# A change to a kernel

A Trainium2 kernel in raw Bass. Each change is traced through the code before it is run; then its result is given, and at the end why.

## The inputs

From the reference program:

~~~python
D_MODEL = 1024
BATCH = 1
SEQ = 512
DEPTH = 2
N_A = DEPTH // 2
N_B = DEPTH - N_A
HG_DK = 128
HG_HEADS = D_MODEL // HG_DK
HG_DV = D_MODEL // HG_HEADS
HG_WIDTH = HG_HEADS * HG_DK
HG_VWIDTH = HG_HEADS * HG_DV
HG_CHUNK = 64
ATT_HD = 64
ATT_QH = D_MODEL // ATT_HD
ATT_KVH = 4
ATT_G = ATT_QH // ATT_KVH
WINDOW = 128
FFN_HIDDEN = -(-8 * D_MODEL // (3 * 256)) * 256
PLE_DIM = 256
DEEPNORM_ALPHA = (2.0 * DEPTH) ** 0.25
DEEPNORM_BETA = (8.0 * DEPTH) ** -0.25
LN_EPS = 1e-5
RMS_EPS = 1e-6
kernel_name = 'yoco_hgrn2_swa_sink_alibi_deepnorm'
_drawn_inputs = setup_inputs
def setup_inputs(seed: int = 0) -> dict:
    key = jax.random.key(seed)
    ks = jax.random.split(key, 24)
    D = D_MODEL
    nrm = lambda k, shape, scale: jax.random.normal(k, shape, jnp.float32) * scale
    kvd = ATT_KVH * ATT_HD
    qd = ATT_QH * ATT_HD
    return {
        'x': nrm(ks[0], (BATCH, SEQ, D), 1.0),
        'p': nrm(ks[1], (DEPTH, BATCH, SEQ, PLE_DIM), 1.0),
        'a_w_in': jnp.concatenate([
            nrm(ks[2], (N_A, D, 2 * HG_WIDTH), D ** -0.5),
            nrm(ks[3], (N_A, D, HG_VWIDTH), D ** -0.5 * DEEPNORM_BETA),
            nrm(ks[4], (N_A, D, HG_VWIDTH), D ** -0.5)], axis=-1),
        'a_lower_bound': nrm(ks[5], (N_A + 1, HG_WIDTH), 0.5),
        'a_norm_gain': 1.0 + nrm(ks[6], (N_A, HG_DV), 0.05),
        'a_w_out': nrm(ks[7], (N_A, HG_VWIDTH, D), HG_VWIDTH ** -0.5 * DEEPNORM_BETA),
        'kv_w': jnp.concatenate([
            nrm(ks[8], (D, kvd), D ** -0.5),
            nrm(ks[9], (D, kvd), D ** -0.5 * DEEPNORM_BETA)], axis=-1),
        'kv_b': nrm(ks[10], (2 * kvd,), 0.02),
        'b_w_q': nrm(ks[11], (N_B, D, qd), D ** -0.5),
        'b_b_q': nrm(ks[12], (N_B, qd), 0.02),
        'b_sinks': nrm(ks[13], (N_B, ATT_QH), 1.0),
        'b_w_out': nrm(ks[14], (N_B, qd, D), qd ** -0.5 * DEEPNORM_BETA),
        'b_b_out': nrm(ks[15], (N_B, D), 0.02),
        'ffn_w_gate_up': nrm(ks[16], (DEPTH, D, 2 * FFN_HIDDEN), D ** -0.5),
        'ffn_w_down': nrm(ks[17], (DEPTH, FFN_HIDDEN, D), FFN_HIDDEN ** -0.5 * DEEPNORM_BETA),
        'ple_w_up': nrm(ks[18], (DEPTH, PLE_DIM, D), PLE_DIM ** -0.5 * DEEPNORM_BETA),
        'ple_w_gate': nrm(ks[19], (DEPTH, D, D), D ** -0.5),
        'ple_b_gate': nrm(ks[20], (DEPTH, D), 0.02),
        'ln_gain': 1.0 + nrm(ks[21], (DEPTH, 3, D), 0.05),
        'ln_bias': nrm(ks[22], (DEPTH, 3, D), 0.02),
    }
def setup_inputs(seed=0):
    import zlib
    import numpy as np
    out = dict(_drawn_inputs(seed))
    spreads = {}
    factors = {'a_lower_bound': 4.652,
     'a_norm_gain': 5.055,
     'kv_b': 8.0,
     'b_b_q': 64.0,
     'b_sinks': 7.24,
     'b_b_out': 4.05,
     'ple_b_gate': 27.74}
    for name, (base, spread) in spreads.items():
        noise = np.random.default_rng([zlib.crc32(name.encode()), seed]).standard_normal(out[name].shape)
        drawn = base * np.exp(spread * noise) if base else spread * noise
        out[name] = __import__('jax').numpy.asarray(drawn.astype(out[name].dtype))
    for name, factor in factors.items():
        out[name] = (out[name] * factor).astype(out[name].dtype)
    return out
~~~

## The kernel

This version passes the check below. Parts that the changes do not touch are left out, as marked.

~~~python
from contextlib import ExitStack
import concourse.bass as bass
from concourse import mybir
F32 = mybir.dt.float32
F32R = mybir.dt.float32r
BF16 = mybir.dt.bfloat16
U16 = mybir.dt.uint16
ALU = mybir.AluOpType
ACT = mybir.ActivationFunctionType
AX_X = mybir.AxisListType.X
P = 128
def yoco_trunk(nc, x_in, p_in, a_w_in, a_lb, a_gain, a_w_out, kv_w, kv_b, w_q, b_q, sinks, w_o, b_o,
               w_gu, w_dn, w_up, w_gate, b_gate, ln_g, ln_b, out):
    S, D = x_in.shape[1:]
    NT = D // P
    TT = S // P
    HEADS = NT
    KVD = kv_w.shape[1] // 2
    KVH, HD = 4, 64
# ... lines 20 to 28 left out
    LEVELS = P.bit_length() - 1
    FT = F // P
    PARTS = [8, 8, FT - 16]
# ... lines 32 to 37 left out
    R_HG = 0
    R_WO = R_HG + HEADS
    at = R_WO + NT // 4
# ... lines 41 to 56 left out
    M_HG, M_GU, M_AT = 0, [[8, 16, 24], [38, 46, 54]], 30
    with ExitStack() as ctx:
# ... lines 59 to 66 left out
        mid_hi = sb("mid_hi", [P, NT, S], F32R)
        mid_lo = sb("mid_lo", [P, NT, S], F32R)
# ... lines 69 to 77 left out
        vec = sb("vec", [P, 160])
        lbs = sb("lbs", [P, 3, HEADS])
# ... lines 80 to 87 left out
        q_t, f_t, k_raw, k_dec, q_dec, g_t = (carve(S) for _ in range(6))
# ... lines 89 to 93 left out
        tot = [f_t] + [carve(S >> l) for l in range(1, LEVELS + 1)]
        o_sq, o_row, o_rms, o_inv, o_n, o_g = (carve(S) for _ in range(6))
        eye_m = carve(S // 2).bitcast(BF16)
        lvl_m = [carve(S // 4).bitcast(BF16) for _ in range(LEVELS)]
# ... lines 98 to 120 left out
        C_LB = C_PG + LAYERS * NT
        C_NG = C_LB + 2 * NT
        N_ALL = C_NG + 1
# ... lines 124 to 135 left out
        mid_ready = sem("mid_ready")
        sq_r, sf_r, sn_r, sg_r, vt_r = (sem(n) for n in ("sig_q", "sig_f", "sig_n", "sig_g", "v_copied"))
        q_r, f_r, k_r, g_r = (sem(n) for n in ("q_ready", "forget_ready", "k_ready", "gate_ready"))
        kd0_r, kd_r, qd_r, tot_r = (sem(n) for n in ("kdec_begun", "kdec_ready", "qdec_ready", "totals"))
        pe_vtr, vrow_r, pe_diag, pe_lvl, a_r = (sem(n) for n in
# ... lines 141 to 143 left out
        osq_r, orow_r, pe_ms, rms_r, oinv_r, on_r, og_r, oh_r = (
# ... lines 145 to 162 left out
        def freed(r):
            return r - (HEADS - 1)
        def x_before(n):
            return NT + 2 * NT * n
        def half(hf):
            return slice(hf * HALF, (hf + 1) * HALF)
        def f32(ap):
            return ap.bitcast(F32)
# ... lines 171 to 178 left out
        def _(sp):
# ... lines 180 to 190 left out
            sp.dma_start(vec_rows[C_LB - N_A:C_NG - N_A, 1, :], a_lb.rearrange("l (t p) -> (l t) p", p=P)
                         ).then_inc(vecs_landed, 16)
            sp.dma_start(vec_rows[C_NG - N_A:N_ALL - N_A, 1, :], a_gain).then_inc(vecs_landed, 16)
            sp.dma_start(x_rows, x_in.rearrange("b (t p) d -> p (b t) d", p=P)).then_inc(rows_landed, 16)
            def load(r, par, u, src, kt):
                s = 2 * par + u
                if not (isinstance(r, int) and r == 0):
# ... lines 198 to 200 left out
            def tile_of(w, n, k0, kt):
                return w[k0 * P:(k0 + kt) * P, bass.ds(n, P)].rearrange("(k p) n -> p k n", p=P)
# ... lines 203 to 212 left out
            with sp.Fori(1, HEADS) as h:
                head_units(h)
            square(R_WO, a_w_out[0])
            for layer in range(LAYERS):
# ... lines 217 to 225 left out
                for part, n in enumerate(PARTS):
                    with sp.Fori(0, n // 2) as i:
# ... lines 228 to 248 left out
        def _(pool):
# ... lines 250 to 256 left out
            for l in range(LEVELS):
                pool.memset(lvl_m[l], 1.0).then_inc(masks, 1)
            pool.wait_ge(masks, 1 + LEVELS)
            pool.affine_select(out=eye_m, in_=eye_m, compare_op=ALU.not_equal, fill=1.0, base=0,
                               pattern=[[0, TT], [-1, P]], channel_multiplier=1).then_inc(masks, 1)
            for l in range(LEVELS):
# ... lines 263 to 265 left out
            pool.wait_ge(masks, 2 + 2 * LEVELS)
            for l in range(LEVELS):
# ... lines 268 to 270 left out
            def head(h):
                pool.wait_ge(k_r, h + 1)
                if not isinstance(h, int):
                    pool.wait_ge(pe_kt, h)
                    pool.wait_ge(st_r, 3 * h)
                for l in range(LEVELS):
                    if l == 0:
                        pool.wait_ge(f_r, h + 1)
                    else:
                        pool.wait_ge(tot_r, LEVELS * h + l)
                    pair = tot[l].rearrange("p (b two) -> p b two", two=2)
                    pool.tensor_tensor(tot[l + 1], pair[:, :, 0], pair[:, :, 1], ALU.mult).then_inc(tot_r, 1)
                    if l == 0:
                        pool.tensor_copy(k_dec, k_raw).then_inc(kd0_r, 1)
            head(0)
            with pool.Fori(1, HEADS) as h:
                head(h)
            def centre(n):
                for hf in range(2):
                    pool.wait_ge(mean_r, 2 * n + hf + 1)
                    for k in range(NT):
                        pool.tensor_tensor(x[:, k, half(hf)], x[:, k, half(hf)], mean[:, half(hf)], ALU.subtract
# ... lines 293 to 312 left out
        def _(act):
            def split_hi(r, par, kt):
                for u in range(2):
                    s = 2 * par + u
                    act.wait_ge(w_landed[s], 16 * (r + 1))
                    if kt > NT:
                        layer = R_PLE.index(r if r in R_PLE else r - 1)
                        act.wait_ge(up_landed[s], 16 * (2 * layer + r - R_PLE[layer] + 1))
                    if not (isinstance(r, int) and r == 0):
                        act.wait_ge(unit_done, 4 * r + 2 * par - 2)
                    act.activation(w_hi[:, s, 0:kt * P], w_raw[:, s, 0:kt * P], ACT.Copy).then_inc(w_hi_ready, 1)
            split_hi(0, 0, NT)
            act.wait_ge(lb_ready, 1)
            act.activation(lbs[:, 0, :], lbs[:, 2, :], ACT.Sigmoid).then_inc(lb_ready, 1)
            for k in range(NT):
                act.wait_ge(x_f32, k + 1)
                act.activation(x_hi[:, k, :], x[:, k, :], ACT.Copy).then_inc(x_hi_ready, 1)
            def embedding_hi(layer):
                for k in range(PT):
                    act.wait_ge(turned, 1 + NT + PT * layer + k + 1)
                    act.activation(pe_hi[:, k, :], bank[:, 4 + k, :], ACT.Copy).then_inc(p_hi_ready, 1)
            embedding_hi(0)
            def project(i):
                act.wait_ge(unit_done, 4 * i + 2)
                act.activation(s_q, bank[:, 0, :], ACT.Sigmoid).then_inc(sq_r, 1)
                act.activation(s_f, bank[:, 1, :], ACT.Sigmoid).then_inc(sf_r, 1)
                act.activation(s_n, bank[:, 1, :], ACT.Sigmoid, scale=-1.0).then_inc(sn_r, 1)
            def project_vg(i):
                act.wait_ge(unit_done, 4 * i + 4)
                act.activation(v_t, bank[:, 2, :], ACT.Copy).then_inc(vt_r, 1)
                act.activation(s_g, bank[:, 3, :], ACT.Sigmoid).then_inc(sg_r, 1)
            def keys(h):
                act.wait_ge(pe_kt, h + 1)
                act.activation(kd_row[:, :, :], bank[:, 6, 0:3 * P].rearrange("p (c k) -> p c k", c=3), ACT.Copy
                               ).then_inc(kt_r, 1)
            def readout(h):
                act.wait_ge(pe_o, h + 1)
                act.activation(o_sq, bank[:, 6, :], ACT.Square).then_inc(osq_r, 1)
                act.activation(o_row, bank[:, 6, :], ACT.Copy).then_inc(orow_r, 1)
                act.wait_ge(pe_ms, h + 1)
                act.activation(o_rms, bank[:, 7, :], ACT.Sqrt, bias=eps_rms).then_inc(rms_r, 1)
            def mixed(h):
                act.wait_ge(og_r, h + 1)
                act.activation(mid_hi[:, bass.ds(h, 1), :].rearrange("p a s -> p (a s)"), o_g, ACT.Copy
                               ).then_inc(oh_r, 1)
            eps_rms = vec[:, N_ALL:N_ALL + 1]
            split_hi(0, 1, NT)
# ... lines 360 to 367 stand in the diff
                project(i)
                keys(i - 1)
                readout(i - 1)
# ... lines 371 to 378 stand in the diff
            def squares(n, r, par):
                pp = 2 * r + par
                if pp == NT // 2 - 1:
                    act.activation(vec[0:1, N_ALL + 1 + n:N_ALL + 2 + n], eps_rms[0:1, :], ACT.Sqrt)
                for u in range(2 if pp < NT // 2 - 1 else 1):
                    j = 2 * pp + u
                    act.wait_ge(y_r, (NT + 1) * n + j + 1)
                    if pp == 1:
                        act.wait_ge(sumsq_r, 6 * n + 1)
                    elif pp > 1:
                        act.wait_ge(sumsq_r, 6 * n + 2 * pp - 2 + u)
                    act.activation(sq[u], x[:, j, :], ACT.Square).then_inc(sq_done, 1)
            def norm(n, take_half=None):
                def last_square(hf):
                    if take_half is not None:
                        take_half(hf)
                    act.wait_ge(y_r, (NT + 1) * n + NT + hf)
                    if hf == 0:
                        act.wait_ge(sumsq_r, 6 * n + 5)
                    act.activation(sq[1][:, half(hf)], x[:, NT - 1, half(hf)], ACT.Square).then_inc(sq_done, 1)
                def deviation(hf):
                    act.wait_ge(mean_r, 2 * n + hf + 1)
                    act.activation(mean_sq[:, half(hf)], mean[:, half(hf)], ACT.Square).then_inc(msq_r, 1)
                    act.wait_ge(var_r, 4 * n + 2 * hf + 2)
                    act.activation(rstd[:, half(hf)], var[:, half(hf)], ACT.Sqrt).then_inc(std_r, 1)
                def apply(hf, ks):
                    for k in ks:
                        c = NT * n + k
                        done = x_before(n) + NT * hf + k + 1
                        act.wait_ge(nrm_r, 2 * NT * n + NT * hf + k + 1)
                        act.activation(x[:, k, half(hf)], x[:, k, half(hf)], ACT.Identity,
                                       scale=vec[:, C_G + c:C_G + c + 1], bias=vec[:, C_B + c:C_B + c + 1]
                                       ).then_inc(x_f32, 1)
                        if n < 3 * LAYERS - 1:
                            act.wait_ge(x_f32, done)
                            act.activation(x_hi[:, k, half(hf)], x[:, k, half(hf)], ACT.Copy
                                           ).then_inc(x_hi_ready, 1)
                last_square(0)
                deviation(0)
                last_square(1)
                apply(0, range(3))
# ... lines 420 to 430 left out
            def hidden(layer, part, i, par):
# ... lines 432 to 436 left out
                act.activation(mid_hi[:, bass.ds(2 * i + par, 1), :].rearrange("p a s -> p (a s)"), hid[par],
# ... lines 438 to 444 left out
            def gate(layer, i, par):
# ... lines 446 to 448 left out
                for u in range(2):
# ... lines 450 to 454 left out
                    act.activation(act_t[u], bank[:, 2 * par + u, :], ACT.Sigmoid, bias=vec[:, c:c + 1]
                                   ).then_inc(gate_r, 1)
            rounds(R_WO, 2, NT, NT, lambda i, par: squares(0, i, par), begun=True)
            norm(0)
            for layer in range(LAYERS):
                if layer == 1:
# ... lines 461 to 463 left out
                    for u in range(2):
                        for side in range(2):
                            at_ = slice(HD * side, HD * side + HD)
                            ins = act.activation(k_pad[at_, 2 * u + side, WIN:], bank[at_, u, :], ACT.Identity,
                                                 bias=vec[at_, C_KV + u:C_KV + u + 1])
# ... lines 469 to 471 left out
                    for u in range(2):
                        act.activation(v_cols[:, u, :], bank[:, 2 + u, :], ACT.Identity,
                                       bias=vec[:, C_KV + 2 + u:C_KV + 3 + u]
                                       ).then_inc(bank_free[1] if u else v_w, 1)
                    for n in range(QH + 3):
# ... lines 477 to 494 left out
                        if n >= 3 and (n - 3) % 2 == 1:
                            t = (n - 3) // 2
                            act.wait_ge(pv_done, 2 * t + 2)
                            act.activation(mid_hi[:, t, :], bank[:, 6, :], ACT.Copy).then_inc(ohi_r, 1)
                    def project_out(i, par):
                        r = R_AO + i
                        for u in range(2):
# ... lines 502 to 507 left out
                            act.activation(act_t[u], bank[:, 2 * par + u, :], ACT.Identity,
                                           bias=vec[:, C_BO + j:C_BO + j + 1]).then_inc(biased, 1)
                        squares(3, i, par)
                    def project_last(hf):
                        if hf == 0:
                            act.wait_ge(y_r, (NT + 1) * 3 + NT - 2)
                        last_tile(act_t[1], hf, R_AO + 1, 3, ACT.Identity, vec[:, C_BO + NT - 1:C_BO + NT]
# ... lines 515 to 518 left out
                for part, n in enumerate(PARTS):
# ... lines 520 to 525 left out
                    with act.Fori(0, n // 2 - 1) as i:
                        gate_up(i, NT)
                    gate_up(n // 2 - 1, n)
                    last = part == len(PARTS) - 1
                    rounds(R_DN[layer][part], 2, n, KMAX if last else NT,
                           lambda i, par: squares(3 * layer + 1, i, par) if last else None)
# ... lines 532 to 535 left out
                def gate_last(hf):
                    c = C_PG + NT * layer + NT - 1
                    last_tile(act_t[1], hf, R_PLE[layer] + 1, 3 * layer + 2, ACT.Sigmoid, vec[:, c:c + 1]
# ... lines 539 to 542 left out
        def _(dve):
            def split_lo(r, par, kt):
                for u in range(2):
                    s = 2 * par + u
                    dve.wait_ge(w_hi_ready, 4 * r + s + 1)
                    dve.tensor_tensor(w_lo[:, s, 0:kt * P], w_raw[:, s, 0:kt * P], f32(w_hi[:, s, 0:kt * P]),
                                      ALU.subtract).then_inc(w_lo_ready, 1)
            dve.memset(vec[:, N_ALL:N_ALL + 1], 1e-6)
            dve.wait_ge(turned, 1)
            dve.tensor_copy(vec[:, 0:N_A], bank[:, 4, 0:N_A])
            dve.tensor_copy(vec[:, N_A:N_ALL], bank[:, 4, P:P + N_ALL - N_A]).then_inc(turn_read, 1)
            dve.wait_ge(turn_read, 1)
            dve.tensor_tensor(lbs[:, 2, :], vec[:, C_LB:C_LB + NT], vec[:, C_LB + NT:C_LB + 2 * NT], ALU.subtract
                              ).then_inc(lb_ready, 1)
            for k in range(NT):
                dve.wait_ge(turned, 2 + k)
                dve.tensor_copy(x[:, k, :], bank[:, 4 + (k + 1) % 4, :]).then_inc(x_f32, 1)
                dve.wait_ge(x_hi_ready, k + 1)
                dve.tensor_tensor(x_lo[:, k, :], x[:, k, :], f32(x_hi[:, k, :]), ALU.subtract).then_inc(x_ready, 1)
            split_lo(0, 0, NT)
            dve.wait_ge(lb_ready, 2)
            dve.tensor_scalar(lbs[:, 1, :], lbs[:, 0, :], -1.0, 1.0, ALU.mult, ALU.add).then_inc(lb_ready, 1)
            def embedding_lo(layer):
                for k in range(PT):
                    dve.wait_ge(p_hi_ready, PT * layer + k + 1)
                    dve.tensor_tensor(pe_lo[:, k, :], bank[:, 4 + k, :], f32(pe_hi[:, k, :]), ALU.subtract
                                      ).then_inc(p_lo_ready, 1)
            embedding_lo(0)
            dve.memset(a_mat, 0.0).then_inc(a_r, 1)
            dve.wait_ge(lb_ready, 3)
            def project(i):
                dve.wait_ge(sq_r, i + 1)
                dve.scalar_tensor_tensor(q_t, bank[:, 0, :], QSCALE, s_q, ALU.mult, ALU.mult).then_inc(q_r, 1)
                dve.wait_ge(sf_r, i + 1)
                dve.tensor_scalar(f_t, s_f, lbs[:, 1, bass.ds(i, 1)], lbs[:, 0, bass.ds(i, 1)], ALU.mult, ALU.add
                                  ).then_inc(f_r, 1)
                dve.wait_ge(sn_r, i + 1)
                dve.tensor_scalar(k_raw, s_n, lbs[:, 1, bass.ds(i, 1)], None, ALU.mult).then_inc(k_r, 1)
            def gate_of(i):
                dve.wait_ge(sg_r, i + 1)
                dve.tensor_tensor(g_t, bank[:, 3, :], s_g, ALU.mult).then_inc(g_r, 1)
            def query(i):
# ... lines 585 to 591 stand in the diff
                dve.wait_ge(kd0_r, h + 1)
                for l in range(LEVELS):
                    dve.wait_ge(pe_lvl, LEVELS * h + l + 1)
                    dve.wait_ge(a_r, (LEVELS + 1) * h + l + 2)
                    if l:
                        dve.wait_ge(tot_r, LEVELS * h + l)
                        dve.wait_ge(kd_r, LEVELS * h + l)
                    dve.wait_ge(qd_r, (LEVELS + 1) * h + l + 1)
                    dve.tensor_tensor(second(q_dec, l), second(q_dec, l), totals(l, 0), ALU.mult).then_inc(qd_r, 1)
                    dve.tensor_tensor(first(k_dec, l), first(k_dec, l), totals(l, 1), ALU.mult).then_inc(kd_r, 1)
# ... lines 602 to 607 stand in the diff
                term = bank[:, 7, 0:3 * P].rearrange("p (c v) -> p c v", c=3)
                dve.tensor_copy(state[:, 0, :], term[:, 0, :]).then_inc(st_r, 1)
                for c in (1, 2):
# ... lines 611 to 654 stand in the diff
                us = range(2 if pp < NT // 2 - 1 else 1)
                dve.wait_ge(y_r, (NT + 1) * n + j + len(us))
                if pp == 0:
                    dve.tensor_tensor(sum_y, x[:, 0, :], x[:, 1, :], ALU.add).then_inc(sumy_r, 1)
                    dve.wait_ge(sq_done, (NT + 1) * n + 2)
                    dve.tensor_tensor(sum_sq, sq[0], sq[1], ALU.add).then_inc(sumsq_r, 1)
                else:
                    for u in us:
                        dve.wait_ge(sumy_r, 6 * n + 2 * pp - 1 + u)
                        dve.tensor_tensor(sum_y, sum_y, x[:, j + u, :], ALU.add).then_inc(sumy_r, 1)
                    for u in us:
                        dve.wait_ge(sq_done, (NT + 1) * n + j + u + 1)
                        dve.wait_ge(sumsq_r, 6 * n + 2 * pp - 1 + u)
                        dve.tensor_tensor(sum_sq, sum_sq, sq[u], ALU.add).then_inc(sumsq_r, 1)
            def free_bank(par):
                dve.engine_nop().then_inc(bank_free[par], 1)
            def norm(n, take_half):
                def moments(hf):
                    at_ = half(hf)
                    dve.wait_ge(stat_mm, 2 * n + hf + 1)
                    dve.tensor_copy(mean[:, at_], bank[:, 6 + hf, 0:HALF]).then_inc(mean_r, 1)
                    dve.wait_ge(msq_r, 2 * n + hf + 1)
                    dve.tensor_tensor(var[:, at_], bank[:, 6 + hf, HALF:S], mean_sq[:, at_], ALU.subtract
                                      ).then_inc(var_r, 1)
                    dve.wait_ge(var_r, 4 * n + 2 * hf + 1)
                    dve.tensor_scalar(var[:, at_], var[:, at_], 0.0, 1e-5, ALU.max, ALU.add).then_inc(var_r, 1)
                def invert(hf):
                    dve.wait_ge(std_r, 2 * n + hf + 1)
                    dve.reciprocal(rstd[:, half(hf)], rstd[:, half(hf)]).then_inc(rstd_r, 1)
                    dve.wait_ge(rstd_r, 2 * n + hf + 1)
                def low(hf, k):
                    if n < 3 * LAYERS - 1:
                        dve.wait_ge(x_hi_ready, x_before(n) + NT * hf + k + 1)
                        dve.tensor_tensor(x_lo[:, k, half(hf)], x[:, k, half(hf)], f32(x_hi[:, k, half(hf)]),
                                          ALU.subtract).then_inc(x_ready, 1)
                def scale(hf, k):
                    dve.wait_ge(cen_r, 2 * NT * n + NT * hf + k + 1)
                    dve.tensor_tensor(x[:, k, half(hf)], x[:, k, half(hf)], rstd[:, half(hf)], ALU.mult
                                      ).then_inc(nrm_r, 1)
                take_half(0)
                moments(0)
# ... lines 696 to 712 left out
            def rounds(r0, n, kt, next_kt, take, begun=False):
                for i in range(n):
                    if i or not begun:
                        split_lo(r0 + i, 1, kt)
                    take(i, 0)
                    if next_kt is not None or i < n - 1:
                        split_lo(r0 + i + 1, 0, kt if i < n - 1 else next_kt)
                    take(i, 1)
            def add_to_stream(n, r0, scale, final):
                def take(i, par):
                    r = r0 + i
                    for u in range(2):
# ... lines 725 to 728 left out
                        ins = dve.scalar_tensor_tensor(x[:, j, :], x[:, j, :], scale, bank[:, 2 * par + u, :],
                                                       ALU.mult, ALU.add)
# ... lines 731 to 739 left out
            def add_half(n, r, scale):
                def take(hf):
# ... lines 742 to 745 left out
                    at_ = x[:, NT - 1, half(hf)]
                    dve.scalar_tensor_tensor(at_, at_, scale, bank[:, 3 if hf == 0 else 0, 0:HALF],
                                             ALU.mult, ALU.add).then_inc(y_r, 1)
                return take
            def hidden(layer, part, i, par):
# ... lines 751 to 753 left out
                dve.tensor_tensor(hid[par], bank[:, 2 * par + 1, :], act_t[par], ALU.mult
                                  ).then_inc(bank_free[par], 1)
                dve.wait_ge(hhi_r[layer], n + 1)
                at_ = bass.ds(2 * i + par, 1)
                dve.tensor_tensor(mid_lo[:, at_, :].rearrange("p a s -> p (a s)"), hid[par],
                                  f32(mid_hi[:, at_, :]).rearrange("p a s -> p (a s)"), ALU.subtract
                                  ).then_inc(mid_ready, 1)
            rounds(R_WO, 2, NT, NT, add_to_stream(0, R_WO, ALPHA, True), begun=True)
            norm(0, add_half(0, R_WO + 1, ALPHA))
            for layer in range(LAYERS):
                if layer == 1:
                    split_lo(R_KV, 1, NT)
# ... lines 766 to 771 left out
                    split_lo(R_Q, 0, NT)
# ... lines 773 to 778 left out
                    def query_tile(j):
                        dve.wait_ge(unit_done, 4 * R_Q + j + 1)
                        dve.tensor_scalar(q_s[j % 2], bank[:, 7, :], vec[:, C_BQ + j:C_BQ + j + 1], ASCALE,
                                          ALU.add, ALU.mult).then_inc(q_ok, 1)
# ... lines 783 to 785 left out
                    for n in range(QH + 3):
                        b = n % 2
                        if n in SPLIT_AT:
                            split_lo(R_Q + SPLIT_AT[n] // 2, SPLIT_AT[n] % 2, NT)
                        if n < QH:
# ... lines 791 to 794 left out
                            dve.scalar_tensor_tensor(scores[b].rearrange("p b s -> p (b s)"), dist, -slope,
                                                     bank[:, 2 * b:2 * b + 2, :].rearrange("p a s -> p (a s)"),
                                                     ALU.mult, ALU.add).then_inc(sc_r, 1)
# ... lines 798 to 800 left out
                            dve.tensor_scalar(stat[:, b, 1, :], stat[:, b, 0, :], sink[:, n:n + 1], -1.0,
                                              ALU.max, ALU.mult).then_inc(nmx_r, 1)
# ... lines 803 to 808 left out
                        if 1 <= n <= QH:
# ... lines 810 to 814 left out
                            dve.reciprocal(stat[:, c, 4, :], stat[:, c, 3, :]).then_inc(rden_r, 1)
                            dve.wait_ge(rden_r, m + 1)
                            for blk in range(TT):
                                ins = dve.tensor_scalar(scores[c][:, blk, :], scores[c][:, blk, :],
                                                        stat[:, c, 4, blk:blk + 1], None, ALU.mult)
                            ins.then_inc(p_r, 1)
                        if n >= 3 and (n - 3) % 2 == 1:
                            t = (n - 3) // 2
                            dve.wait_ge(ohi_r, t + 1)
                            dve.tensor_tensor(mid_lo[:, t, :], bank[:, 6, :], f32(mid_hi[:, t, :]),
                                              ALU.subtract).then_inc(mid_ready, 1)
                        if n % 2 == 0 and n // 2 + 1 < NT:
                            query_tile(n // 2 + 1)
                    def project_out(i, par):
                        for u in range(2):
# ... lines 830 to 833 left out
                            dve.scalar_tensor_tensor(x[:, j, :], x[:, j, :], ALPHA, act_t[u], ALU.mult, ALU.add
# ... lines 835 to 838 left out
                    def project_last(hf):
                        dve.wait_ge(biased, NT + hf)
                        at_ = x[:, NT - 1, half(hf)]
                        dve.scalar_tensor_tensor(at_, at_, ALPHA, act_t[1][:, half(hf)], ALU.mult, ALU.add
# ... lines 843 to 846 left out
                for part, n in enumerate(PARTS):
                    r = R_GU[layer][part]
                    def gate_up(i, next_kt):
                        split_lo(r + i, 1, NT)
                        hidden(layer, part, i, 0)
                        split_lo(r + i + 1, 0, next_kt)
                        hidden(layer, part, i, 1)
                    with dve.Fori(0, n // 2 - 1) as i:
                        gate_up(i, NT)
                    gate_up(n // 2 - 1, n)
                    last = part == len(PARTS) - 1
                    rounds(R_DN[layer][part], 2, n, KMAX if last else NT,
                           add_to_stream(3 * layer + 1, R_DN[layer][part], ALPHA if part == 0 else 1.0, last))
                norm(3 * layer + 1, add_half(3 * layer + 1, R_DN[layer][-1] + 1, 1.0))
                def embed(i, par):
                    for u in range(2):
# ... lines 863 to 866 left out
                        ins = dve.tensor_tensor(hid[u], bank[:, 4 + u, :], act_t[u], ALU.mult)
# ... lines 868 to 873 left out
                    for u in range(2):
# ... lines 875 to 877 left out
                        dve.scalar_tensor_tensor(x[:, j, :], x[:, j, :], ALPHA, hid[u], ALU.mult, ALU.add
                                                 ).then_inc(y_r, 1)
                    sums(3 * layer + 2, i, par)
                def embed_last(hf):
                    dve.wait_ge(gate_r, (NT + 1) * layer + NT + hf)
                    dve.tensor_tensor(hid[1][:, half(hf)], bank[:, 5 if hf == 0 else 1, 0:HALF],
                                      act_t[1][:, half(hf)], ALU.mult).then_inc(up_r, 1)
                    dve.wait_ge(up_r, 3 * layer + 2 + hf)
                    at_ = x[:, NT - 1, half(hf)]
                    dve.scalar_tensor_tensor(at_, at_, ALPHA, hid[1][:, half(hf)], ALU.mult, ALU.add
# ... lines 888 to 895 left out
        def _(pe):
            def product(to, s, k, hi, lo, start, stop):
                cols = slice(k * P, (k + 1) * P)
# ... lines 899 to 901 left out
            def free(r, par, taken=None):
                if taken is not None:
                    pe.wait_ge(taken, r)
                elif not isinstance(r, int) or r > 0:
                    pe.wait_ge(bank_free[par], freed(r))
            def pair(r, par, kt, hi, lo, ready, base, also=None, taken=None, ks=None):
                for k in range(kt) if ks is None else ks:
                    if k == 0:
                        free(r, par, taken)
                    if ready is not None:
                        pe.wait_ge(ready, base + k + 1)
                    for u in range(2):
                        s = 2 * par + u
                        if k == 0:
                            pe.wait_ge(w_lo_ready, 4 * r + s + 1)
                        ins = product(bank[:, s, :], s, k, hi[:, k, :], lo[:, k, :], k == 0, k == kt - 1)
                        if k == kt - 1:
                            ins.then_inc(unit_done, 1)
                    if also is not None:
                        also(k)
# ... lines 922 to 937 left out
            def statistics(n, hf):
                at_, to = half(hf), bank[:, 6 + hf, :]
                pe.wait_ge(sumy_r, 6 * n + 6)
                pe.matmul(to[:, 0:HALF], ones_d[:, :], sum_y[:, at_], start=True, stop=False)
                pe.wait_ge(y_r, (NT + 1) * n + NT + hf)
                pe.matmul(to[:, 0:HALF], ones_d[:, :], x[:, NT - 1, at_], start=False, stop=True)
                pe.wait_ge(sumsq_r, 6 * n + 6)
                pe.matmul(to[:, HALF:S], ones_d[:, :], sum_sq[:, at_], start=True, stop=False)
                pe.wait_ge(sq_done, (NT + 1) * n + NT + hf)
                pe.matmul(to[:, HALF:S], ones_d[:, :], sq[1][:, at_], start=False, stop=True
                          ).then_inc(stat_mm, 1)
            def closing(r, kt, hi, lo, ready, base, n, up=False):
                whole = slice(0, S)
# ... lines 951 to 1002 left out
            def recur(h, step):
                if step == 1:
# ... lines 1005 to 1008 left out
                    pe.wait_ge(k_r, h + 1)
                    pe.wait_ge(q_r, h + 1)
                    for c in range(TT):
                        at_ = slice(c * P, (c + 1) * P)
                        ins = pe.matmul(bank[:, 7, at_], k_raw[:, at_], q_t[:, at_], start=True, stop=True)
                    ins.then_inc(pe_diag, 1)
                elif 2 <= step <= LEVELS + 1:
                    l = step - 2
                    pe.wait_ge(qd_r, (LEVELS + 1) * h + l + 1)
                    if l == 0:
                        pe.wait_ge(kd0_r, h + 1)
                    else:
                        pe.wait_ge(kd_r, LEVELS * h + l)
                    pe.wait_ge(a_r, (LEVELS + 1) * h + (l + 1 if l >= 2 else 1))
                    for c in range(TT):
                        at_ = slice(c * P, (c + 1) * P)
                        ins = pe.matmul(bank[:, 4 + l % 2, c * 64:(c + 1) * 64].rearrange(
                            "p (b r) -> p b r", r=1 << l), k_dec[:, at_], second(q_dec[:, at_], l),
                            start=True, stop=True)
                    ins.then_inc(pe_lvl, 1)
                elif step == LEVELS + 2:
                    pe.wait_ge(kd_r, LEVELS * h + LEVELS)
                    pe.wait_ge(vrow_r, h + 1)
                    for c in range(3):
                        ins = pe.transpose(bank[:, 6, c * P:(c + 1) * P], k_dec[:, c * P:(c + 1) * P], ident[:, :])
                    ins.then_inc(pe_kt, 1)
                elif step == LEVELS + 4:
                    pe.wait_ge(kt_r, h + 1)
                    pe.wait_ge(a_r, (LEVELS + 1) * h + 2)
                    for c in range(3):
                        ins = pe.matmul(bank[:, 7, c * P:(c + 1) * P], kd_row[:, c, :], v_row[:, c, :],
                                        start=True, stop=True)
                    ins.then_inc(pe_ds, 1)
                elif step == LEVELS + 6:
                    pe.wait_ge(a_r, (LEVELS + 1) * (h + 1) + 1)
                    pe.wait_ge(qd_r, (LEVELS + 1) * (h + 1))
                    pe.wait_ge(st_r, 3 * h + 3)
                    for c in range(TT):
                        at_ = slice(c * P, (c + 1) * P)
                        ins = pe.matmul(bank[:, 6, at_], v_row[:, c, :], a_mat[:, at_], start=True, stop=c == 0)
                        if c:
                            ins = pe.matmul(bank[:, 6, at_], state[:, c - 1, :], q_dec[:, at_],
                                            start=False, stop=True)
                    ins.then_inc(pe_o, 1)
                elif step == LEVELS + 7:
                    pe.wait_ge(osq_r, h + 1)
                    pe.matmul(bank[:, 7, :], ones_v[:, :], o_sq, start=True, stop=True).then_inc(pe_ms, 1)
            pair(0, 0, NT, x_hi, x_lo, x_ready, 0)
            pair(0, 1, NT, x_hi, x_lo, x_ready, 0)
            with pe.Fori(1, HEADS) as i:
                h = i - 1
# ... lines 1060 to 1067 stand in the diff
            def rounds(r0, n, kt, hi, lo, ready, base):
                if n:
                    with pe.Fori(r0, r0 + n) as r:
                        pair(r, 0, kt, hi, lo, ready, base)
                        pair(r, 1, kt, hi, lo, ready, base)
            pair(R_WO + 1, 0, NT, mid_hi, mid_lo, None, 0)
            closing(R_WO + 1, NT, mid_hi, mid_lo, None, 0, 0)
            for layer in range(LAYERS):
                if layer == 1:
                    opening(R_KV, 2)
                    pair(R_KV, 1, NT, x_hi, x_lo, None, 0)
                    pe.wait_ge(v_w, 1)
                    pe.wait_ge(bank_free[1], freed(R_KV + 1))
                    for blk in range(TT):
                        for u in range(2):
                            at_ = (blk % 2) * KVD + u * P
                            ins = pe.transpose(bank[:, 4 + blk // 2, at_:at_ + P],
                                               v_cols[:, u, blk * P:(blk + 1) * P], ident[:, :])
                    ins.then_inc(v_turn, 1)
                    def query_tile(j, ks):
                        for k in ks:
                            if k == 0:
                                pe.wait_ge(w_lo_ready, 4 * R_Q + j + 1)
                                if j:
                                    pe.wait_ge(q_ok, j)
                            ins = product(bank[:, 7, :], j % 4, k, x_hi[:, k, :], x_lo[:, k, :],
                                          k == 0, k == NT - 1)
                        if NT - 1 in ks:
                            ins.then_inc(unit_done, 1)
                    def scores_of(n):
                        b, g = n % 2, n // G
                        rows = slice(HD * (n % 2), HD * (n % 2) + HD)
                        pe.wait_ge(q_ok, n // 2 + 1)
                        if n == 0:
                            pe.wait_ge(k_ok, KVH)
                        if n >= 2:
                            pe.wait_ge(sc_r, n - 1)
                        for blk in range(TT):
                            ins = pe.matmul(bank[:, 2 * b + blk // 2, (blk % 2) * 2 * WIN:(blk % 2 + 1) * 2 * WIN],
                                            q_s[n // 2 % 2][rows, blk * P:(blk + 1) * P],
                                            k_pad[rows, g, blk * WIN:(blk + 2) * WIN], start=True, stop=True)
                        ins.then_inc(s_done, 1)
# ... lines 1110 to 1112 left out
                    scores_of(0)
                    for n in range(QH + 2):
                        if n + 1 < QH:
                            scores_of(n + 1)
                        if 1 <= n <= QH:
# ... lines 1118 to 1124 left out
                            for blk in range(TT):
                                for side in range(2):
                                    at_ = (blk % 2) * 2 * P + side * P
                                    ins = pe.transpose(bank[:, 4 + blk // 2, at_:at_ + P],
# ... lines 1129 to 1133 left out
                        if 2 <= n:
                            m = n - 2
                            kvh, t = m // G, m // 2
                            rows = slice(HD * (m % 2), HD * (m % 2) + HD)
                            vs = slice(HD * kvh, HD * kvh + HD)
                            pe.wait_ge(pta_r, m + 1)
                            pe.wait_ge(ptb_r, m + 1)
                            if t >= 1:
                                pe.wait_ge(mid_ready, M_AT + t)
# ... lines 1143 to 1149 left out
                    rounds(R_AO, 1, NT, mid_hi, mid_lo, mid_ready, M_AT)
                    pair(R_AO + 1, 0, NT, mid_hi, mid_lo, None, 0)
                    closing(R_AO + 1, NT, mid_hi, mid_lo, None, 0, 3)
                for part, n in enumerate(PARTS):
                    r = R_GU[layer][part]
                    if part == 0:
                        opening(r, 3 * layer)
                        pair(r, 1, NT, x_hi, x_lo, None, 0)
                    rounds(r + (part == 0), n // 2 - (part == 0), NT, x_hi, x_lo, None, 0)
                    r, base = R_DN[layer][part], M_GU[layer][part]
                    if part < len(PARTS) - 1:
                        rounds(r, 2, n, mid_hi, mid_lo, mid_ready, base)
                    else:
                        rounds(r, 1, n, mid_hi, mid_lo, mid_ready, base)
                        pair(r + 1, 0, n, mid_hi, mid_lo, None, 0)
                        closing(r + 1, n, mid_hi, mid_lo, None, 0, 3 * layer + 1)
                n = 3 * layer + 2
                for pp in range(NT // 2 - 1):
# ... lines 1168 to 1179 left out
                    for u in range(2):
                        up_product(bank[:, 4 + u, :], 2 * par + u, slice(0, S)).then_inc(unit_done, 1)
# ... lines 1182 to 1209 left out
~~~

## The check

Each version is built for the chip and then run in the instruction-level simulator with its race detector on. The run must end, and the outputs must be finite and agree with the reference within bounds. A version can fail by a data race, a semaphore race, a deadlock, NaN or inf, wrong values, a read of memory that it has not written, or a refusal by the build. The simulator fills memory that was never written with NaN and refuses most reads of bytes that still belong to an earlier tile.

## Change 1, to the kernel above

~~~diff
--- before.py
+++ after.py
@@ -360,8 +360,10 @@
             split_hi(1, 0, NT)
             project(0)
             project_vg(0)
-            with act.Fori(1, HEADS) as i:
+            def head(i):
                 split_hi(i, 1, NT)
+                if not (isinstance(i, int) and i == 1):
+                    mixed(i - 2)
                 split_hi(i + 1, 0, NT)
                 act.wait_ge(q_r, i)
                 act.wait_ge(k_r, i)
@@ -371,8 +373,11 @@
                 act.wait_ge(pe_vtr, i)
                 act.wait_ge(g_r, i)
                 project_vg(i)
-                mixed(i - 1)
+            head(1)
+            with act.Fori(2, HEADS) as i:
+                head(i)
             split_hi(R_WO, 1, NT)
+            mixed(HEADS - 2)
             keys(HEADS - 1)
             readout(HEADS - 1)
             mixed(HEADS - 1)
@@ -585,7 +590,7 @@
                 dve.wait_ge(q_r, i + 1)
                 dve.wait_ge(f_r, i + 1)
                 dve.tensor_tensor(q_dec, q_t, f_t, ALU.mult).then_inc(qd_r, 1)
-            def scores_of(h):
+            def scores_of(h, read_before):
                 dve.wait_ge(pe_diag, h + 1)
                 dve.tensor_copy(v_row[:, :, :].rearrange("p c v -> p (c v)"), bank[:, 6, :]).then_inc(vrow_r, 1)
                 dve.copy_predicated(a_mat, eye_m.bitcast(U16), bank[:, 7, :]).then_inc(a_r, 1)
@@ -602,6 +607,10 @@
                     shape = "p (b r) -> p b r"
                     dve.copy_predicated(second(a_mat, l), lvl_m[l].bitcast(U16).rearrange(shape, r=1 << l),
                                         bank[:, 4 + l % 2, 0:S // 2].rearrange(shape, r=1 << l)).then_inc(a_r, 1)
+                    if read_before:
+                        readout(h - 1, l)
+                    if l == 4:
+                        gate_of(h)
             def states(h):
                 dve.wait_ge(pe_ds, h + 1)
                 dve.wait_ge(tot_r, LEVELS * h + LEVELS)
@@ -611,44 +620,54 @@
                     dve.wait_ge(st_r, 3 * h + c)
                     dve.scalar_tensor_tensor(state[:, c, :], state[:, c - 1, :], tot[LEVELS][:, c:c + 1],
                                              term[:, c, :], ALU.mult, ALU.add).then_inc(st_r, 1)
-            def readout(h):
-                dve.wait_ge(rms_r, h + 1)
-                dve.reciprocal(o_inv, o_rms).then_inc(oinv_r, 1)
-                dve.wait_ge(oinv_r, h + 1)
-                dve.tensor_tensor(o_n, o_row, o_inv, ALU.mult).then_inc(on_r, 1)
-                dve.wait_ge(on_r, h + 1)
-                dve.scalar_tensor_tensor(o_g, o_n, vec[:, C_NG:C_NG + 1], g_t, ALU.mult, ALU.mult
-                                         ).then_inc(og_r, 1)
-                dve.wait_ge(oh_r, h + 1)
-                at_ = bass.ds(h, 1)
-                dve.tensor_tensor(mid_lo[:, at_, :].rearrange("p a s -> p (a s)"), o_g,
-                                  f32(mid_hi[:, at_, :]).rearrange("p a s -> p (a s)"), ALU.subtract
-                                  ).then_inc(mid_ready, 1)
+            def gated(h):
+                dve.wait_ge(orow_r, h + 1)
+                dve.wait_ge(g_r, h + 1)
+                dve.scalar_tensor_tensor(o_n, o_row, vec[:, C_NG:C_NG + 1], g_t, ALU.mult, ALU.mult
+                                         ).then_inc(on_r, 1)
+            def readout(h, piece):
+                if piece < 4:
+                    if piece == 0:
+                        dve.wait_ge(rms_r, h + 1)
+                    at_ = slice(piece * P, (piece + 1) * P)
+                    dve.reciprocal(o_inv[:, at_], o_rms[:, at_]).then_inc(oinv_r, 1)
+                elif piece == 5:
+                    dve.wait_ge(oinv_r, 4 * h + 4)
+                    dve.wait_ge(on_r, h + 1)
+                    dve.tensor_tensor(o_g, o_n, o_inv, ALU.mult).then_inc(og_r, 1)
+                elif piece == 6:
+                    dve.wait_ge(oh_r, h + 1)
+                    at_ = bass.ds(h, 1)
+                    dve.tensor_tensor(mid_lo[:, at_, :].rearrange("p a s -> p (a s)"), o_g,
+                                      f32(mid_hi[:, at_, :]).rearrange("p a s -> p (a s)"), ALU.subtract
+                                      ).then_inc(mid_ready, 1)
             split_lo(0, 1, NT)
             dve.wait_ge(masks, 2 + 3 * LEVELS)
             split_lo(1, 0, NT)
             project(0)
             query(0)
-            gate_of(0)
-            with dve.Fori(1, HEADS) as i:
+            def head(i):
                 split_lo(i, 1, NT)
-                scores_of(i - 1)
+                scores_of(i - 1, not (isinstance(i, int) and i == 1))
                 split_lo(i + 1, 0, NT)
-                dve.wait_ge(pe_diag, i)
                 project(i)
                 states(i - 1)
                 dve.wait_ge(pe_o, i)
                 query(i)
-                readout(i - 1)
-                gate_of(i)
+                gated(i - 1)
+            head(1)
+            with dve.Fori(2, HEADS) as i:
+                head(i)
             dve.wait_ge(k_r, HEADS)
             dve.engine_nop().then_inc(bank_free[0], 1)
+            split_lo(R_WO, 1, NT)
+            scores_of(HEADS - 1, True)
             dve.wait_ge(g_r, HEADS)
             dve.engine_nop().then_inc(bank_free[1], 1)
-            split_lo(R_WO, 1, NT)
-            scores_of(HEADS - 1)
             states(HEADS - 1)
-            readout(HEADS - 1)
+            gated(HEADS - 1)
+            for piece in range(LEVELS):
+                readout(HEADS - 1, piece)
             def sums(n, i, par):
                 pp = 2 * i + par
                 j = 2 * pp
@@ -1060,8 +1079,10 @@
                 pair(i, 0, NT, x_hi, x_lo, None, 0, lambda k: recur(h, k), k_r)
                 pair(i, 1, NT, x_hi, x_lo, None, 0, lambda k: recur(h, NT + k), g_r)
             last = HEADS - 1
-            pair(R_WO, 0, NT, mid_hi, mid_lo, mid_ready, M_HG, lambda k: recur(last, k), ks=range(last))
-            pair(R_WO, 1, NT, mid_hi, mid_lo, mid_ready, M_HG, lambda k: recur(last, last + k), ks=range(last))
+            steps = [(0, range(last - 1), 0), (1, range(last - 1), last - 1), (0, [last - 1], last - 1),
+                     (1, [last - 1], last)]
+            for par, ks, first_step in steps:
+                pair(R_WO, par, NT, mid_hi, mid_lo, mid_ready, M_HG, lambda k: recur(last, first_step + k), ks=ks)
             recur(last, 2 * last)
             pair(R_WO, 0, NT, mid_hi, mid_lo, mid_ready, M_HG, ks=[last])
             pair(R_WO, 1, NT, mid_hi, mid_lo, mid_ready, M_HG, ks=[last])
~~~

### Trace

1. Hunks in order.
 - ACT loop: becomes `head(i)`, with trip 1 peeled. `mixed` moves one head later, to `mixed(i - 2)` after `split_hi(i, 1, NT)`, and the tail gains `mixed(HEADS - 2)`. Touches og_r, oh_r, mid_hi, o_g.
 - DVE `scores_of(h, read_before)`: after each level, `readout(h - 1, l)` if asked for, and `gate_of(h)` at l == 4. Touches bank 3, s_g, g_t, g_r.
 - DVE `readout`: split into `gated` (o_row, g_t into o_n) and pieces 0–3 (reciprocal quarters), 5 (o_g), 6 (mid_lo). oinv_r now counts four per head.
 - DVE loop: peeled. `gate_of` and `wait_ge(pe_diag, i)` go; `gated(i - 1)` ends the trip.
 - DVE tail: the `bank_free[1]` nop now follows `split_lo(R_WO, 1, NT)` and `scores_of(HEADS - 1, True)`.
 - PE tail: R_WO's interleaving with steps 0..14 is cut differently (banks 0–3, mid_ready, bank_free).

2. Constants: D = 1024 gives NT = HEADS = 8, TT = 4 and LEVELS = 7. R_WO = 0 + 8 = 8, and PE's `last` is 7. `freed(8)` = 8 - 7 = 1.

3. ACT `mixed(i - 2)` at i = 2: it waits og_r 1. DVE trip 2 runs `scores_of(1, True)` and increments og_r in piece 5 at l = 5, which needs PE recurrence step 7. That step is `also(7)` of `pair(2, 0)`. The pair's weights are slots 0 and 1, from `split_hi(2, 0)` and `split_lo(2, 0)` of trip 1. Its `taken` is k_r >= 2, met by `project(1)` in trip 1. Nothing in that path needs ACT beyond `mixed(0)`, so a middle trip such as i = 4 is met in the same way.

4. Piece 6 in trip i waits oh_r i - 1, produced by `mixed(i - 2)` in the same ACT trip. At l = 6 DVE also needs step 8, the first `also` of `pair(i, 1)`, whose `free` waits g_r >= i. Does `gate_of(i - 1)` come early enough? It runs at l == 4, after step 6, and step 6 is in `pair(i, 0)` at k = 6. `pair(i, 1)` also needs w_lo_ready 4i + 3, from the split at the head of the DVE trip. The loop closes without a cycle.

5. Is bank 3 still safe? `gate_of(i - 1)` reads it after sg_r i, and PE overwrites it in `pair(i, 1)` after g_r i. s_g is rewritten by `project_vg(i)` after ACT's `wait_ge(g_r, i)`. Both readers are covered.

6. o_rms: DVE quarters for head h - 1 are read at l = 0..3 of `scores_of(h)`. ACT rewrites o_rms after pe_ms h + 1, which follows PE step 13, and step 13 waits `a_r` at 8(h + 1) + 1, the last level copy. The quarters precede that copy in the DVE FIFO. Piece 0 waits rms_r h for the data. The four quarters cover 512 columns, and `oinv_r` at 4h + 4 matches four increments a head.

7. o_row is rewritten by ACT after pe_o, which needs `st_r` 3h + 3 from `states(h)`, placed after `gated(h - 1)` on DVE. o_n and g_t have their DVE readers earlier in the same queue, with DVE's own waits between reader and rewrite: on `st_r` in `states(h)` for o_n, on `a_r` in `scores_of(h)` for g_t. o_g is rewritten only after the previous piece 6 has waited oh_r for ACT's read. New operands are SBUF tensors from partition 0 with a [P, 1] scalar from `vec`, legal for DVE.

8. The removed `dve.wait_ge(pe_diag, i)`: `scores_of(i - 1)` opens with `dve.wait_ge(pe_diag, h + 1)`, and h + 1 = i. The same wait on the same queue precedes `project(i)`, so the removed one was redundant.

9. PE tail by hand, first_step + k. `(0, range(6), 0)` gives steps 0..5. `(1, range(6), 6)` gives steps 6..11. `(0, [6], 6)` gives step 12, `(1, [6], 7)` gives step 13, and `recur(last, 14)` follows. Every step appears once. Levels are `l = step - 2`, so par 0 issues l = 0..3 only; l = 4, 5, 6 are steps 6, 7, 8, at k = 0, 1, 2 of par 1.

10. What must PE pass before step 6? In `pair(8, 1, ...)` at k = 0, the code calls `free(r, par, taken)` before the products, and `also(k)` comes after them. `taken` is None and r = 8 > 0, so it runs `pe.wait_ge(bank_free[par], freed(r))`, which is bank_free[1] >= 1.

11. Who increments bank_free[1]? For heads 1..7 the pairs use `taken` (k_r, g_r), and no printed loop line increments it. The first printed producer is `dve.engine_nop().then_inc(bank_free[1], 1)`, now placed after `scores_of(HEADS - 1, True)` and `dve.wait_ge(g_r, HEADS)`. Other printed increments, in `hidden` and the layer code, come later in the DVE and ACT streams.

12. DVE inside `scores_of(7, True)`: l = 0..3 are served by PE steps 2..5. At l = 4 it runs `dve.wait_ge(pe_lvl, LEVELS * h + l + 1)` = 54. The earlier heads give 49 and l = 0..3 give 53. The 54th comes from step 6, which PE issues only after bank_free[1] reaches 1. DVE raises that only after all seven levels.

13. Could g_r let it through another way? `gate_of(7)` also sits after the l = 4 copy, so g_r stays at 7, and this `pair` call does not wait on g_r anyway. ACT is no way out: its tail stops at `mixed(6)` on og_r 7, which needs piece 5 at l = 5. PE is blocked in its own in-order stream and no other engine can issue step 6. The cycle is PE on bank_free[1], DVE on pe_lvl 54.

14. Does the passing order confirm the count? Before the change, step 6 sat in par 0 at k = 6, and the bank_free[1] nop came before `scores_of(HEADS - 1)`. Neither edge existed. The new `range(last - 1)` moves step 6 across the bank wait, while moving the gate into level 4 puts the release behind it.

15. Weighing: the loop's rewritten accesses close by steps 3 to 8, and no race was found on the way to the tail. The tail cycle does not depend on timing. Head 7's recurrence is expected to stop for ever at level 4, with PE, DVE and ACT waiting: a deadlock.

Verdict before the run: it deadlocks (chance of passing: 3 in 100).

### Result

The version deadlocked.

~~~text
DeadlockException: Deadlock detected!
simulate(): machine quiescent with 26 timeline(s) still parked — deadlock:
  core 0 I-2923: parked on SemWait { wait: SyncWait { sync_type: semaphore, id: 146, ant_name: Some("level_done"), wait_mode: sem_ge_imm, wait_value: Some(54), wait_reg: None }, receive_overhead_ns: 11 }
  core 0 I-5359: parked on SemWait { wait: SyncWait { sync_type: semaphore, id: 112, ant_name: Some("bank_free1"), wait_mode: sem_ge_imm, wait_value: Some(1), wait_reg: None }, receive_overhead_ns: 12 }
  core 0 I-677: parked on SemWait { wait: SyncWait { sync_type: semaphore, id: 172, ant_name: Some("mean_r"), wait_mode: sem_ge_imm, wait_value: Some(1), wait_reg: None }, receive_overhead_ns: 35 }
[cut]
~~~

## Trying a fix

Steps 10 to 13 found it: `level_done` 54 is DVE at level 4 of head 7, `bank_free1` 1 is PE before step 6, and `mean_r` waits downstream. The gate must precede level 4, and PE must take bank 3 on `g_r`, as the loop does.

~~~diff
--- before.py
+++ after.py
@@ -610,5 +610,5 @@
                     if read_before:
                         readout(h - 1, l)
-                    if l == 4:
+                    if l == 3:
                         gate_of(h)
             def states(h):
@@ -1083,5 +1083,6 @@
                      (1, [last - 1], last)]
             for par, ks, first_step in steps:
-                pair(R_WO, par, NT, mid_hi, mid_lo, mid_ready, M_HG, lambda k: recur(last, first_step + k), ks=ks)
+                pair(R_WO, par, NT, mid_hi, mid_lo, mid_ready, M_HG, lambda k: recur(last, first_step + k),
+                     g_r if par else None, ks=ks)
             recur(last, 2 * last)
             pair(R_WO, 0, NT, mid_hi, mid_lo, mid_ready, M_HG, ks=[last])
~~~

Level 3 is served by step 5, so `gate_of(7)` can raise `g_r` to 8 before PE needs it for step 6. Steps 6 to 8 then serve levels 4 to 6, and piece 6 gives `mid_ready` 7 before k = 6. The nop still supplies the first `bank_free[1]` count, so `freed(9)` = 2 keeps its arithmetic. The remaining risk is a fault in the tail that the deadlock hid; none is visible in the printed lines. Chance of passing: 87 in 100.

The patched version passed the check.

The run confirms that the two edits together end the deadlock, and no race appeared in the tail behind it; the patched version was not run on a chip. The patch cures the fault: `g_r` follows the read of bank 3. It gives up the gate's place at level 4 in all heads. "The gate must precede level 4" holds only while step 6 stays behind the wait of par 1. With the `g_r` wait kept, issuing step 6 before that wait would also serve (not run), but not as the `also` of par 0's k = 6: that product waits for `mid_ready` 7, which needs step 8. Nor is `g_r` the only way for PE to take bank 3: the nop moved to just after `gate_of(7)` at level 3 would release it too (not run). Neither edit was tested alone.

## Why change 1 failed

The rule is in the code: each queue issues in order, and a wait blocks all that follows it. A release must therefore not stand behind work that the waiting engine serves only after that wait; work that it serves before the wait, as step 5 serves level 3 in the patched version, does no harm. Before the change, PE issued all of levels 0 to 4 in par 0, and DVE raised bank_free[1] ahead of `scores_of(HEADS - 1)`, so neither half of the cycle existed.

A chip would hang too: the Trainium skill lists unsatisfiable semaphore waits among the causes of kernel hangs.

The trace in hindsight. Steps 10 to 13 decided it and hold: the wait for bank_free[1] in front of the first `also` of par 1, the release behind all seven levels, and the count on pe_lvl. Step 11 rested partly on left-out lines, since it could count only printed increments of bank_free[1]; the wait still parked at 1 settles that none came. The closures of steps 3 to 8 about the loop agree with a run that reached head 7, and the patched version keeps that arrangement, with the gate one level earlier.

To carry over. When a change moves interleaved steps across a bank wait and also delays the increment that releases the bank, list which steps lie behind the wait and check that the releasing engine needs none of them first, in the peeled tail as well as in the loop.
